# A change to a kernel

A Trainium2 kernel in Tile. Each change is traced through the code before it is run; then its result is given, and at the end why.

## The inputs

From the reference program:

~~~python
D_MODEL = 1024
BATCH = 1
SEQ = 1024
DEPTH = 1
GRID_W = 64
CTX_LEN = 256
HG_DK = 128
HG_WIDTH = D_MODEL // 2
HG_HEADS = HG_WIDTH // HG_DK
HG_CHUNK = 64
SC_WIDTH = D_MODEL // 4
SC_TAPS = 3
SG_WIDTH = D_MODEL // 4
SG_HEADS = 4
SG_HEAD_DIM = SG_WIDTH // SG_HEADS
SG_CHUNK = 128
MIX_WIDTH = HG_WIDTH + SC_WIDTH + SG_WIDTH
HG_STATE_COLS = 3 * HG_WIDTH
IN_COLS = 5 * HG_WIDTH + 3 * SC_WIDTH + 2 * SG_WIDTH
D_FF = 2816
N_MOD = 6
ALPHA = (2 * DEPTH) ** 0.25
BETA = (8 * DEPTH) ** -0.25
EPS = 1e-6
TINY = 1e-30
O_Q = 3 * HG_WIDTH
O_G = 4 * HG_WIDTH
O_SC = 5 * HG_WIDTH
O_SG = O_SC + 3 * SC_WIDTH
F32 = jnp.float32
_first_inputs = first_inputs
_narrow_inputs = first_inputs
D_RWKV = 512
HEAD_SIZE = 64
N_RWKV_HEADS = D_RWKV // HEAD_SIZE
D_CONV = D_MODEL - D_RWKV
CONV_WIDTH = 31
D_DECAY_LORA = 64
D_AAA_LORA = 64
D_GATE_LORA = 128
D_FF_2 = 4 * D_MODEL
RMS_EPS = 1e-6
GN_EPS = 64e-5
LN_EPS = 1e-5
D_IN = D_RWKV_IN + 2 * D_CONV
HEAD_DIM = 64
SB_HEADS = 8
def setup_inputs(seed=0):
    out = dict(first_inputs(seed))
    for name, value in second_inputs(seed + 1).items():
        if name != "x":
            out[name + "_2"] = value
    for name, value in third_inputs(seed + 2).items():
        if name != "x":
            out[name + "_3"] = value
    return out
def setup_inputs(seed=0):
    import zlib
    import numpy as np
    out = dict(_drawn_inputs(seed))
    spreads = {}
    factors = {'c_3': 3.293,
     'w_ada_3': 3.169,
     'b_ada_3': 8.0,
     'norm_g_3': 8.0,
     'w_in_3': 3.057,
     'sinks_3': 8.0,
     'w_out_3': 3.113,
     'final_g_3': 5.638}
    for name, (base, spread) in spreads.items():
        noise = np.random.default_rng([zlib.crc32(name.encode()), seed]).standard_normal(out[name].shape)
        drawn = base * np.exp(spread * noise) if base else spread * noise
        out[name] = jnp.asarray(drawn.astype(out[name].dtype))
    for name, factor in factors.items():
        out[name] = (out[name] * factor).astype(out[name].dtype)
    return out
~~~

## The kernel

This version passes the check below. Parts that the changes do not touch are left out, as marked.

~~~python
import math
from contextlib import ExitStack, nullcontext
import concourse.bass as bass
import concourse.tile as tile
from concourse import mybir
F32 = mybir.dt.float32
F32R = mybir.dt.float32r
I32 = mybir.dt.int32
ACT = mybir.ActivationFunctionType
ALU = mybir.AluOpType
AX = mybir.AxisListType
PSUM = bass.MemoryType.PSUM
# ... lines 13 to 26 left out
def f32(ap):
    return ap.bitcast(F32)
class Kern:
    def __init__(self, ctx, tc, a, out):
        self.ctx, self.tc, self.nc, self.a, self.out = ctx, tc, tc.nc, a, out
        self.raws = {}
        self.const = ctx.enter_context(tc.tile_pool(name="const", bufs=1, reuse_waits="tile"))
        self.wp = ctx.enter_context(tc.tile_pool(name="wp", bufs=1, reuse_waits="tile"))
        dr = ctx.enter_context(tc.tile_pool(name="dram", bufs=1, space=DRAM))
        self.mixd = dr.tile([1024, 1024], F32, name="mixd")
        self.xd = dr.tile([1024, 1024], F32, name="xd")
        self.rowd = dr.tile([3, 1024], F32, name="rowd")
        self.xt1d = dr.tile([1024, 1024], F32, name="xt1d")
        self.xta = ctx.enter_context(tc.tile_pool(name="xta", bufs=8))
        self.open_xtb()
# ... lines 42 to 51 stand in the diff
        nc.vector.memset(self.ident, 1.0)
        nc.gpsimd.affine_select(out=self.ident, in_=self.ident, pattern=[[1, 128]], base=0,
# ... lines 54 to 70 left out
        res, base, at = {}, 0, 0
# ... lines 72 to 95 left out
    def split(self, raw, hl, low=None):
        nc = self.nc
        nc.scalar.copy(hl[:, 0], raw)
# ... lines 99 to 105 stand in the diff
        self.nc.sync.dma_start(out=raw, in_=w[:, c0:c0 + 128].rearrange("(k p) c -> p k c", p=128))
        return raw
# ... lines 108 to 111 left out
        raw = self.raws.pop((w.tensor.name, c0), None)
        if raw is None:
            raw = self.raw_a(w, c0)
        hl = self.hl_tile()
        self.split(raw.rearrange("p k c -> p (k c)"), hl, low)
        return hl
    def w_b(self, w, r0, nk, c0, n, scale=None, hl=None, low=None):
        raw = self.wp.tile([128, nk, n], F32, tag="raw", name="raw", bufs=2)
        self.nc.sync.dma_start(out=raw, in_=w[r0:r0 + 128 * nk, c0:c0 + n].rearrange("(k p) c -> p k c", p=128))
        if scale is not None:
            self.nc.gpsimd.tensor_tensor(out=raw, in0=raw, in1=scale[:, None, :].to_broadcast([128, nk, n]), op=ALU.mult)
        if hl is None:
            hl = self.hl_tile()
        self.split(raw.rearrange("p k c -> p (k c)"), hl[:, :, :nk * n], low)
        return hl
    def mm3(self, ps, terms, after=None):
# ... lines 128 to 134 left out
    def proj_a(self, ps, hl, xt, after=None):
        self.mm3(ps, [(hl[:, 0, k * 128:(k + 1) * 128], hl[:, 1, k * 128:(k + 1) * 128],
                       xt[k][:, 0], xt[k][:, 1]) for k in range(8)], after)
    def terms_b(self, xt, t, hls, nk, n, k0=0):
        r = []
        for i, hl in enumerate(hls):
            for j in range(nk):
                k = k0 + i * nk + j
                r.append((xt[k][:, 0, t * 128:(t + 1) * 128], xt[k][:, 1, t * 128:(t + 1) * 128],
# ... lines 144 to 158 left out
    def ln_apply(self, out, x, mv):
        self.nc.vector.tensor_scalar(out=out, in0=x, scalar1=mv[:, 0:1], scalar2=mv[:, 1:2],
                                     op0=ALU.subtract, op1=ALU.mult)
    def ln_affine(self, x, g, b, pool):
        nc = self.nc
        mv = self.ln_stats(x, pool, LN_EPS_1)
        nc.vector.scalar_tensor_tensor(out=x, in0=x, scalar=mv[:, 0:1], in1=g, op0=ALU.subtract, op1=ALU.mult)
        nc.vector.scalar_tensor_tensor(out=x, in0=x, scalar=mv[:, 1:2], in1=b, op0=ALU.mult, op1=ALU.add)
    def ln_apply_act(self, out, x, mv, pool):
        nc = self.nc
        nb = pool.tile([128, 1], F32, tag="nb", name="nb", bufs=4)
        nc.gpsimd.tensor_tensor(out=nb, in0=mv[:, 0:1], in1=mv[:, 1:2], op=ALU.mult)
        nc.gpsimd.tensor_scalar(out=nb, in0=nb, scalar1=-1.0, scalar2=1.0, op0=ALU.mult, op1=ALU.mult)
        nc.scalar.activation(out=out, in_=x, func=ACT.Identity, scale=mv[:, 1:2], bias=nb)
    def to_cm(self, tiles, kb, psum, n=4, tag="sm"):
        ps = psum.tile([128, 512], F32, tag=tag, name="tps")
# ... lines 175 to 177 left out
    def put(self, dst, src, scale, bias, tmp, low=None):
# ... lines 179 to 181 left out
        (low or nc.gpsimd).tensor_tensor(out=dst[:, 1], in0=tmp, in1=f32(dst[:, 0]), op=ALU.subtract)
    def put_plain(self, dst, ps):
        nc = self.nc
        nc.scalar.copy(dst[:, 0], ps)
        nc.vector.tensor_tensor(out=dst[:, 1], in0=ps, in1=f32(dst[:, 0]), op=ALU.subtract)
    def put_scaled(self, dst, ps, scale):
        nc = self.nc
        nc.scalar.activation(out=dst[:, 0], in_=ps, func=ACT.Identity, scale=scale)
        nc.vector.scalar_tensor_tensor(out=dst[:, 1], in0=ps, scalar=scale, in1=f32(dst[:, 0]),
                                       op0=ALU.mult, op1=ALU.subtract)
# ... lines 192 to 199 left out
        ps = psum.tile([128, 512], F32, tag="sm", name="ps")
# ... lines 201 to 203 left out
    def ada_rows(self, pool, psum, beside):
        nc, a = self.nc, self.a
        mod = pool.tile([2, 2048], F32, name="mod")
        acc = [psum.tile([128, 512], F32, tag="mm", name="aps") for _ in range(4)]
# ... lines 208 to 212 left out
        for k in range(8):
            ws = [f32(x.tile([128, 2, 512], F32R, tag="xt", name="adaw")).rearrange("p x t -> p (x t)") for x in (self.xta, self.xtb)]
            for h in range(2):
                for c in ([slice(0, 512), slice(512, 1024)] if k == 0 else [slice(0, 1024)]):
# ... lines 217 to 232 left out
        ps = psum.tile([128, 512], F32, tag="sm", name="ps")
        for j in range(4):
            c = slice(j * 512, (j + 1) * 512)
# ... lines 236 to 286 left out
    def norm_load(self, src, t0, n, pool, bufs, after=None):
# ... lines 288 to 335 left out
    def gla_ctx(self, pool, spool, psum, xtc, vc):
# ... lines 337 to 343 left out
                ps = psum.tile([128, 512], F32, tag="mm", name="mps")
# ... lines 345 to 349 left out
        m, tf, tb, at = 1, f[0], f[1], 0
        while m <= 64:
            if m == 1:
                nf, nb = t2
            else:
                n = 512 // m
                nf, nb = f[0][:, at:at + n], f[1][:, at:at + n]
# ... lines 357 to 385 left out
        after = iter([a for a, n in zip(anchors, BESIDE) for _ in range(n)])
# ... lines 387 to 394 left out
                ps = psum.tile([128, 512], F32, tag="mm", name="mps")
# ... lines 396 to 402 left out
        hl = self.w_a(w, 1536 + h * 128)
        for hf in range(2):
            ps = psum.tile([128, 512], F32, tag="mm", name="mps")
# ... lines 406 to 410 left out
    def gla_head(self, h, f, k, q, pool, psum, v, s0, hg):
        nc = self.nc
        qq = pool.tile([128, 2, 1024], F32, tag="qq", name="qq", bufs=1)
        qb, qf = qq[:, 0], qq[:, 1]
# ... lines 415 to 430 left out
        m, tf, tb, at = 1, f[0], f[1], 0
        big = None
        while m <= 64:
# ... lines 434 to 464 left out
            if m == 1:
                nf, nb = t2
            else:
                n = 512 // m
                nf, nb = f[0][:, at:at + n], f[1][:, at:at + n]
# ... lines 470 to 526 left out
            ps = psum.tile([128, 512], F32, tag="mm", name="mps")
            self.mm3(ps, self.terms_b(xts[t // 4], t % 4, hls, 2, 512))
            self.nc.vector.tensor_copy(v[t // 2][:, t % 2], ps)
    def project_g(self, xts, pool, psum, hg):
# ... lines 531 to 534 left out
        hls = [self.w_b(w, 256 * i, 2, 2048, 512, low=nc.vector if i % 2 else None) for i in range(4)]
        for t in range(8):
            ps = psum.tile([128, 512], F32, tag="mm", name="mps")
# ... lines 538 to 550 left out
        hl = self.w_a(w, 2816 + i * 128)
        for hf in range(2):
            next(rest, None)
            ps = psum.tile([128, 512], F32, tag="mm", name="mps")
            self.proj_a(ps, hl, xts[hf])
            nc.scalar.copy(gc[:, hf * 512:hf * 512 + 512], ps)
        hl = self.w_a(w, 3072 + i * 128)
        for hf in range(2):
            next(rest, None)
            ps = psum.tile([128, 512], F32, tag="mm", name="mps")
# ... lines 561 to 568 left out
        hl = self.w_a(w, 2560 + i * 128)
        for hf in range(2):
            next(rest, None)
            ps = psum.tile([128, 512], F32, tag="mm", name="mps")
# ... lines 573 to 576 left out
    def spatial_values(self, xts, pool, psum, anchors):
# ... lines 578 to 588 left out
        ps = psum.tile([128, 512], F32, tag="sm", name="ps")
        for g in range(4):
            nc.tensor.transpose(ps[:, g * 128:(g + 1) * 128], wraw[:, g], self.ident)
        wt = pool.tile([128, 4, 128], F32, tag="tot2", name="sgwt")
        nc.scalar.copy(wt, ps.rearrange("p (g t) -> p g t", g=4))
        vhs = [pool.tile([128, 4, 256], F32, tag="g", name="vh") for _ in range(2)]
        hls = [self.w_b(w, 512 * i, 4, 3584, 256) for i in range(2)]
        after = iter([a for a, n in zip(anchors, BESIDE) for _ in range(2 * n)])
        stats = pool.tile([128, 2, 32], F32, name="sgst")
        parts = []
        for t2 in range(4):
            ps = psum.tile([128, 512], F32, tag="mm", name="mps")
# ... lines 601 to 641 left out
    def mixers_1(self):
        nc, tc, a = self.nc, self.tc, self.a
        with ExitStack() as es:
# ... lines 645 to 647 left out
            vp = es.enter_context(tc.tile_pool(name="a_v", bufs=1, reuse_waits="tile"))
            v = [vp.tile([128, 2, 512], F32, tag="v", name="v", bufs=4) for _ in range(4)]
            with tc.tile_pool(name="a_s", bufs=1, reuse_waits="tile") as sp:
# ... lines 651 to 657 left out
                hls = self.weights_v()
# ... lines 659 to 688 left out
            with ExitStack() as es2:
                cp = es2.enter_context(tc.tile_pool(name="a_c", bufs=1, reuse_waits="tile"))
                xtc = [cp.tile([128, 2, 256], F32R, tag="xtc", name="xtc", bufs=8) for _ in range(8)]
                with tc.tile_pool(name="a_c1", bufs=1, reuse_waits="tile") as cp1:
# ... lines 693 to 699 left out
            gp = es.enter_context(tc.tile_pool(name="a_g", bufs=1, reuse_waits="tile"))
# ... lines 701 to 705 left out
            rest = self.ada_rest(gp, vp, psum)
            next(rest)
            vh, wt, bias = self.spatial_values(xts, gp, psum, anchors)
            mix = [self.short_conv(i, xts, gp, psum, rest) for i in range(2)]
            mix += self.spatial_mix(vh, wt, bias, gp, psum)
            hls = [self.w_a(a["w_in"][0], 3328 + pr * 128) for pr in range(2)]
# ... lines 712 to 715 left out
                    ps = psum.tile([128, 512], F32, tag="mm", name="mps")
# ... lines 717 to 735 left out
    def add_hidden(self, dst, src_ap):
        self.nc.scalar.copy(dst[:, 0], src_ap)
        self.nc.gpsimd.tensor_tensor(out=dst[:, 1], in0=src_ap, in1=f32(dst[:, 0]), op=ALU.subtract)
    def load_mixed(self, dst, k, c0, n, at=0):
        nc = self.nc
        hi, lo = dst[:, 0, at:at + n], dst[:, 1, at:at + n]
        m = self.mixd[k * 128:(k + 1) * 128, c0:c0 + n]
        nc.sync.dma_start(out=f32(lo), in_=m)
        nc.scalar.copy(hi, f32(lo))
        (nc.vector if k % 2 else nc.gpsimd).tensor_tensor(out=lo, in0=f32(lo), in1=f32(hi), op=ALU.subtract)
    def ffn_1(self, mts, psum, pes):
        nc, tc, a = self.nc, self.tc, self.a
        xs = self.open_x()
        with ExitStack() as es:
            p = es.enter_context(tc.tile_pool(name="b_p", bufs=1, reuse_waits="tile"))
            hls = [[], []]
            for ch in range(2):
                for i in range(4):
                    hl = p.tile([128, 2, 1024], F32R, tag="hlx", name="hlx", bufs=4) if ch else None
                    hls[ch].append(self.w_b(a["w_out"][0], 256 * i, 2, ch * 512, 512, hl=hl, low=nc.vector if i % 2 else None))
# ... lines 756 to 760 left out
            for t in range(8):
                x = xs[t]
                nc.sync.dma_start(out=x, in_=a["x"][0, t * 128:(t + 1) * 128, :])
                for ch in range(2):
                    c = slice(ch * 512, ch * 512 + 512)
                    ps = psum.tile([128, 512], F32, tag="mm", name="mps")
                    self.mm3(ps, self.terms_b(mts[t // 4], t % 4, hls[ch], 2, 512))
# ... lines 768 to 775 left out
                xh.append(y)
# ... lines 777 to 786 left out
        with ExitStack() as es:
# ... lines 788 to 801 left out
                    ps = psum.tile([128, 8, 64], F32, tag="mm", name="mps")
# ... lines 803 to 819 left out
                    ps = psum.tile([128, 512], F32, tag="mm", name="mps")
# ... lines 821 to 826 left out
            def down(g):
                for ch in range(2):
                    c = slice(ch * 512, ch * 512 + 512)
                    hl = self.w_b(a["ffn_down"][0], 256 * g, 2, ch * 512, 512, scale=gate[:, c])
                    for t in range(8):
                        ps = psum.tile([128, 512], F32, tag="sm", name="dps")
                        hs = [hid[2 * g, t // 4], hid[2 * g + 1, t // 4]]
                        self.mm3(ps, self.terms_b(hs, t % 4, [hl], 2, 512))
# ... lines 835 to 855 left out
            rows = [self.xtb.tile([128, 2, 512], F32R, tag="xt", name="row") for _ in range(3)]
# ... lines 857 to 859 left out
            hls = [[self.w_b(a["ffn_down"][0], 256 * g, 2, ch * 512, 512, scale=gate[:, ch * 512:ch * 512 + 512])
                    for g in (9, 10)] for ch in range(2)]
            self.load_ahead(a["w_in_2"][0], (12 * 128, 13 * 128))
            for t in range(8):
                x = xs[t]
                for ch in range(2):
                    c = slice(ch * 512, ch * 512 + 512)
                    ps = psum.tile([128, 512], F32, tag="sm", name="dps")
                    hs = [hid[j, t // 4] for j in range(18, 22)]
                    self.mm3(ps, self.terms_b(hs, t % 4, hls[ch], 2, 512))
                    nc.vector.tensor_tensor(out=x[:, c], in0=x[:, c], in1=ps, op=ALU.add)
                self.ln_affine(x, g2, b2, p)
                self.spill(x, t)
# ... lines 873 to 879 stand in the diff
            pes.close()
# ... lines 881 to 883 left out
    def open_half(self, hf, load=True, first=False):
        if first:
            self.xes = ExitStack()
        xp = self.xes.enter_context(self.tc.tile_pool(name=f"xp{hf}", bufs=4, side="right", reuse_waits="tile"))
# ... lines 888 to 898 left out
    def rms_cm(self, xs, hf, pool, psum, xts, put):
        nc = self.nc
        xh = []
        for t in range(4 * hf, 4 * hf + 4):
# ... lines 903 to 905 left out
            xh.append(y)
# ... lines 907 to 913 left out
    def put_half_2(self, xs, hf, psum, dsts):
        for kb in range(8):
            dst = dsts[kb] if dsts else self.xtb.tile([128, 2, 512], F32R, tag="xt", name="xt")
# ... lines 917 to 941 left out
    def masks_2(self, pool, tmp):
# ... lines 943 to 974 left out
        for b in (1, 2, 4, 8, 16):
            t = pool.tile([128, 32], F32, name=f"l32_{b}")
            nc.vector.tensor_tensor(out=t, in0=bd[2 * b], in1=bd[b], op=ALU.subtract)
            if b == 1:
                up = pool.tile([128, 32], F32, name="u32_1")
                lo = tmp.tile([128, 32], F32, name="u32_t")
                nc.vector.tensor_tensor(out=lo, in0=t, in1=low, op=ALU.mult)
                nc.vector.tensor_tensor(out=up, in0=t, in1=lo, op=ALU.subtract)
# ... lines 983 to 996 left out
    def parts(self, ps, hl, xt):
# ... lines 998 to 1006 left out
    def shift_mix(self, i, hf, xts, psum, out):
        nc = self.nc
        mu, mu1, last = self.c2["mu"][:, i:i + 1], self.mu1[:, i:i + 1], self.last[:, i:i + 1]
        hl = yield (self.a["w_in_2"][0], i * 128)
        out = out()
        ps = psum.tile([128, 512], F32, tag="mm", name="mps")
        yield from self.parts(ps, hl, xts[hf])
# ... lines 1014 to 1044 left out
    def rwkv_pre(self, g2, q, rkv, tw, lw, pool, psum):
# ... lines 1046 to 1058 left out
        ps = flat(new())
# ... lines 1060 to 1090 left out
        ps = flat(new())
# ... lines 1092 to 1094 left out
        kk = e("kk")
# ... lines 1096 to 1119 left out
        for b in range(2):
            for h in range(2):
                hp = slice(h * 64, h * 64 + 64)
# ... lines 1123 to 1133 left out
        ps = flat(new()).rearrange("p (t d) -> p t d", t=4)
# ... lines 1135 to 1143 left out
        for h in range(2):
            hp = slice(h * 64, h * 64 + 64)
# ... lines 1146 to 1151 left out
        ps = new()
        nc.tensor.matmul(flat(ps), lhsT=m2["b64"], rhs=flat(a1), start=True, stop=True)
# ... lines 1154 to 1158 left out
        ps = flat(new()).rearrange("p (b c d) -> p b c d", b=2, c=4)
# ... lines 1160 to 1167 left out
    def rwkv_chain(self, st, z, pool, psum):
# ... lines 1169 to 1171 left out
        yp = [psum.tile([128, 2, 2, 64], F32, tag="y", name="yp") for _ in range(2)]
        glv = gl.rearrange("p (b c) -> p b c", b=2)
        for c in range(4):
            pc = psum.tile([128, 3, 2, 64], F32, tag="ch", name="pc")
# ... lines 1176 to 1228 left out
        ps = psum.tile([128, 2, 2, 128], F32, tag="sm", name="ps")
# ... lines 1230 to 1284 left out
        ps = new()
# ... lines 1286 to 1293 left out
        ps = new()
# ... lines 1295 to 1311 left out
            ps = psum.tile([128, 512], F32, tag="mm", name="mps")
# ... lines 1313 to 1318 left out
            ps = psum.tile([128, 512], F32, tag="mm", name="mps")
# ... lines 1320 to 1345 left out
                ps = psum.tile([128, 512], F32, tag="mm", name="ps")
# ... lines 1347 to 1357 left out
                ps = psum.tile([128, 512], F32, tag="mm", name="tps")[:, :256]
# ... lines 1359 to 1369 left out
    def mixers_2(self, xt0, psum, late, es):
# ... lines 1371 to 1374 left out
        lo = es.enter_context(tc.tile_pool(name="r_lo", bufs=1, reuse_waits="tile"))
# ... lines 1376 to 1400 left out
        def out_part(hf, c0):
            yield None
            w = a["w_out_2"][0]
            if hf == 0:
                hls, xt = [(self.w_b(w, 512 * i, 4, c0, 256), 4) for i in range(2)], mts
            else:
                hls = [(self.w_b(w, 512, 4, c0, 256), 4), (self.w_b(w, 0, 2, c0, 256), 2)]
                xt = mts1[4:] + mts1[:2]
            for t in range(4):
                ps = psum.tile([128, 512], F32, tag="mm", name="mps")[:, :256]
# ... lines 1411 to 1428 left out
        P = [self.rwkv_proj(j % 2, j // 2, xts, lo, psum, projs[j]) for j in range(4)]
        L = [self.rwkv_lora(hf, xts, lo, psum, loras[hf]) for hf in range(2)]
        work = L[0] + P[0]
        def feed():
            ready, side, n = [], None, 0
            def ahead():
                if work:
                    g = work.pop(0)
                    if isinstance(g, tuple):
                        ready.append((g, None))
                        return ahead()
                    w = next(g)
                    ready.append((g, None if w is None else self.w_a(*w)))
            ahead()
            while ready:
                g, hl = ready.pop(0)
                if isinstance(g, tuple):
                    if g[0] == "beside":
                        side = g[1]
                    else:
                        for _ in side:
# ... lines 1450 to 1452 left out
                try:
                    g.send(hl)
                    while True:
                        n += 1
                        if side and n % SIDE == 0:
                            next(side, None)
# ... lines 1459 to 1479 left out
        def drive(streams, parts, ntaps):
# ... lines 1481 to 1484 left out
            while left:
                i = min(left, key=lambda i: (done[i] + 0.5) / streams[i][1])
# ... lines 1487 to 1493 left out
                if fed < int(at * parts):
                    with tc.issue_after(self.anchor()):
                        while fed < int(at * parts):
# ... lines 1497 to 1505 left out
        psum.bufs = {"mm": 2, "sm": 3, "ch": 1, "y": 2}
        r = es.enter_context(tc.tile_pool(name="r_p", bufs=1, reuse_waits="tile"))
        cv = ces.enter_context(tc.tile_pool(name="cv_p", bufs=1, reuse_waits="tile"))
        lw = lo.tile([128, 512], F32, name="lw")
        nc.sync.dma_start(out=lw[0:64], in_=a["w_decay_up_2"][0])
        nc.sync.dma_start(out=lw[64:128], in_=a["w_aaa_up_2"][0])
        lg = lo.tile([128, 512], F32, name="lg")
        nc.sync.dma_start(out=lg, in_=a["w_gate_up_2"][0])
        self.gs = [lo.tile([128, 8, 65], F32, name="G")]
        self.yfs = [lo.tile([128, 8, 64], F32, name=f"yf{i}") for i in range(2)]
# ... lines 1516 to 1519 left out
        self.halo = lo.tile([128, 4, 30], F32, name="halo")
        nc.gpsimd.memset(self.halo, 0.0)
        for g in range(2):
            z = r.tile([128, 2, 64], F32, tag="z", name="z", bufs=4)
            nc.gpsimd.memset(z, 0.0)
            zs.append(z)
# ... lines 1526 to 1533 left out
        for u in range(8):
            s = [(chain_post(u), STEPS[0])]
            if u < 7:
                s.append((pre(u + 1), STEPS[1]))
# ... lines 1538 to 1543 left out
    def ffn_2(self, mts, xs):
# ... lines 1545 to 1550 left out
        with ExitStack() as es:
# ... lines 1552 to 1555 left out
            hls = [self.w_b(a["w_out_2"][0], 256, 2, ch * 512, 512) for ch in range(2)]
            for t in range(4):
                for ch in range(2):
                    c = slice(ch * 512, ch * 512 + 512)
                    ps = psum.tile([128, 512], F32, tag="mm", name="mps")
                    self.mm3(ps, self.terms_b(mts[2:4], t, [hls[ch]], 2, 512))
                    nc.vector.tensor_tensor(out=xs[4 + t][:, c], in0=xs[4 + t][:, c], in1=ps, op=ALU.add)
            xts[1] = self.new_xts((0,))[0]
# ... lines 1564 to 1569 stand in the diff
                hl = self.w_a(a["w_ff1_2"][0], j * 128)
                for hf in range(2):
                    ps = psum.tile([128, 512], F32, tag="mm", name="mps")
# ... lines 1573 to 1579 left out
            def down(g):
                for ch in range(2):
                    c = slice(ch * 512, ch * 512 + 512)
                    hl = self.w_b(a["w_ff2_2"][0], 256 * g, 2, ch * 512, 512)
                    for t in range(8):
                        ps = psum.tile([128, 512], F32, tag="sm", name="dps")
                        hs = [hid[2 * g, t // 4], hid[2 * g + 1, t // 4]]
                        self.mm3(ps, self.terms_b(hs, t % 4, [hl], 2, 512))
                        nc.vector.tensor_tensor(out=xs[t][:, c], in0=xs[t][:, c], in1=ps, op=ALU.add)
            for j in range(32):
# ... lines 1590 to 1592 left out
                if j < 28:
                    next(rest, None)
            xta = self.new_xts((0,))[0]
            rows = [self.xtb.tile([128, 2, 512], F32R, tag="xt", name="row") for _ in range(2)]
            g, junk = [f32(r).rearrange("p x t -> p (x t)") for r in rows]
            nc.sync.dma_start(out=g, in_=a["norm_final_g_2"].unsqueeze(0).to_broadcast([128, 1024]))
            hls = [[self.w_b(a["w_ff2_2"][0], 256 * k, 2, ch * 512, 512,
                             hl=p.tile([128, 2, 1024], F32R, tag="hlx", name="hlx", bufs=2) if ch else None)
                    for k in (14, 15)] for ch in range(2)]
            self.load_ahead(a["w_in_3"][0], (0, 512))
            for t in range(8):
                x = xs[t]
                for ch in range(2):
                    c = slice(ch * 512, ch * 512 + 512)
                    ps = psum.tile([128, 512], F32, tag="sm", name="dps")
                    hs = [hid[j, t // 4] for j in range(28, 32)]
                    self.mm3(ps, self.terms_b(hs, t % 4, hls[ch], 2, 512))
                    nc.vector.tensor_tensor(out=x[:, c], in0=x[:, c], in1=ps, op=ALU.add)
                r = self.rms_stat(x, junk, p)
                nc.vector.scalar_tensor_tensor(out=x, in0=x, scalar=r, in1=g, op0=ALU.mult, op1=ALU.mult)
                self.spill(x, t)
# ... lines 1614 to 1619 stand in the diff
            pes.close()
            self.xes.close()
            return xtb
# ... lines 1623 to 1627 left out
    def modulation_3(self, pool, psum):
# ... lines 1629 to 1638 left out
        for q in range(6):
# ... lines 1640 to 1656 left out
            else:
                g = pool.tile([128, 512], F32, tag="adar", name="agate", bufs=3)[0:1]
                c = slice((q - 4) * 512, (q - 4) * 512 + 512)
# ... lines 1660 to 1665 left out
        nc.vector.scalar_tensor_tensor(out=self.scale3, in0=self.scale3, scalar=1.0, in1=c3["norm_g"],
# ... lines 1667 to 1675 stand in the diff
                hi = q[h][hs[h], c]
                nc.scalar.mul(hi, ps[hs[h]], 0.125)
                nc.vector.scalar_tensor_tensor(out=q[h][hs[1 - h], c], in0=ps[hs[h]], scalar=0.125, in1=f32(hi),
                                               op0=ALU.mult, op1=ALU.subtract)
# ... lines 1680 to 1688 stand in the diff
        return [(self.w_a(w, p * 128), put_q), (self.w_a(w, 512 + p * 128), put_k),
                (self.w_a(w, 1536 + p * 128), put_g)], (q, k, kl, sg)
    def cols_3(self, items, xts, psum, halves=(0, 1), after=None):
        for hf in halves:
            for hl, put in items:
                ps = psum.tile([128, 512], F32, tag="mm", name="mps")
                self.proj_a(ps, hl, xts[hf], after)
                put(ps, slice(hf * 512, hf * 512 + 512))
    def stick_pair(self, p, ops, v, opool, pool, psum, store, anchors):
        nc = self.nc
        q, k, kl, sg = ops
        for b in range(8):
# ... lines 1701 to 1722 stand in the diff
                                        compare_op=ALU.is_gt, fill=0.0)
                nc.gpsimd.memset(om[:, n:n + 1], 1.0)
# ... lines 1725 to 1730 stand in the diff
                    ps = psum.tile([128, 4, 128], F32, tag="tp", name="tps")
                    for i in range(m):
                        nc.tensor.transpose(ps[:, i], be[:, (s0 + i) * 128:(s0 + i + 1) * 128], self.ident)
# ... lines 1734 to 1742 stand in the diff
                nc.vector.tensor_tensor(out=y, in0=sg[:, c], in1=yp.rearrange("p b t -> p (b t)"), op=ALU.mult)
                store(p, b // 4, y)
    def window_setup(self, xts, pool, psum):
        nc, a = self.nc, self.a
        kk = [[pool.tile([128, 1024], F32R, name=f"swk{i}{x}") for x in range(2)] for i in range(2)]
        hl = self.w_a(a["w_in_3"][0], 2560)
        for hf in range(2):
            ps = psum.tile([128, 512], F32, tag="mm", name="mps")
            self.proj_a(ps, hl, xts[hf])
            c = slice(hf * 512, hf * 512 + 512)
            for g in range(2):
                src = ps[64 * g:64 * g + 64]
                for o in range(2):
                    hi, lo = [x[64 * o:64 * o + 64, c] for x in kk[g]]
                    nc.scalar.copy(hi, src)
                    nc.vector.tensor_tensor(out=lo, in0=src, in1=f32(hi), op=ALU.subtract)
        vt = pool.tile([128, 8, 128], F32, name="swv")
        hl = self.w_a(a["w_in_3"][0], 2688)
        for hf in range(2):
            ps = psum.tile([128, 512], F32, tag="mm", name="mps")
# ... lines 1763 to 1765 left out
            ps = psum.tile([128, 4, 128], F32, tag="tp", name="tps")
# ... lines 1767 to 1777 left out
        return kk, vt, rel, sink
    def window_pair(self, p, xts, kk, vt, rel, sink, pool, psum, store, ready, anchors):
        nc = self.nc
        q = [pool.tile([128, 1024], F32R, tag="swq", name="swq", bufs=4) for _ in range(2)]
        hs = (slice(0, 64), slice(64, 128))
        sg = pool.tile([128, 1024], F32, tag="swg", name="swg", bufs=1)
        def put_q(ps, c):
            for h in range(2):
                hi = q[h][hs[h], c]
                nc.scalar.mul(hi, ps[hs[h]], 0.125)
                nc.vector.scalar_tensor_tensor(out=q[h][hs[1 - h], c], in0=ps[hs[h]], scalar=0.125, in1=f32(hi),
                                               op0=ALU.mult, op1=ALU.subtract)
# ... lines 1790 to 1792 left out
        after = iter([a for a, n in zip(anchors, WIN) for _ in range(n)])
        for c0, put in ((2048, put_q), (2816, put_g)):
            self.cols_3([(self.w_a(self.a["w_in_3"][0], c0 + p * 128), put)], xts, psum, after=after)
# ... lines 1796 to 1799 left out
        for b in range(8):
            if b % 4 == 0:
                yp = psum.tile([128, 4, 128], F32, tag="y", name="yp")
            j0 = 128 if b == 0 else 0
            n = 256 - j0
            s0 = b * 128 - 128 + j0
# ... lines 1806 to 1816 stand in the diff
            sk = sink[:, 2 * p:2 * p + 2]
            nc.vector.tensor_tensor(out=st[:, 0], in0=st[:, 0], in1=sk, op=ALU.max)
            nc.vector.tensor_tensor(out=st[:, 1], in0=sk, in1=st[:, 0], op=ALU.subtract)
# ... lines 1820 to 1828 left out
            nb = n // 128
            ps = psum.tile([128, 2, 2, 128], F32, tag="tp", name="tps")
            for h in range(2):
                for i in range(nb):
                    nc.tensor.transpose(ps[:, h, i], pr[:, h, i * 128:(i + 1) * 128], self.ident)
# ... lines 1834 to 1842 stand in the diff
                y = pool.tile([128, 512], F32, tag="yo", name="yo", bufs=2)
                c = slice((b // 4) * 512, (b // 4) * 512 + 512)
                nc.vector.tensor_tensor(out=y, in0=sg[:, c], in1=yp.rearrange("p b t -> p (b t)"), op=ALU.mult)
                store(4 + p, b // 4, y)
        return anchors
    def mixers_3(self, xta, psum, late):
# ... lines 1849 to 1861 left out
        with ExitStack() as es:
# ... lines 1863 to 1866 left out
            psum.pool = es.enter_context(tc.tile_pool(name="s_ps", bufs=1, space=PSUM, reuse_waits="tile"))
            psum.bufs = {"mm": 2, "z": 3, "tp": 2, "y": 1}
            self.cols_3(items, xts, psum, (1,))
            p2 = es.enter_context(tc.tile_pool(name="s_q", bufs=1, reuse_waits="tile"))
            v = p2.tile([128, 8, 512], F32, name="v3")
            hls = [self.w_b(a["w_in_3"][0], 256 * i, 2, 1024, 512) for i in range(4)]
            for t in range(8):
                ps = psum.tile([128, 512], F32, tag="mm", name="mps")
                self.mm3(ps, self.terms_b(xts[t // 4], t % 4, hls, 2, 512))
                nc.scalar.copy(v[:, t], ps)
            anchors = []
# ... lines 1878 to 1894 left out
    def finish_3(self, mts, p, psum):
        nc, a = self.nc, self.a
        gate3, fg = [p.tile([128, 1024], F32, tag="swq", name="row", bufs=4) for _ in range(2)]
# ... lines 1898 to 1904 stand in the diff
            x = p.tile([128, 1024], F32, tag="xr", name="xr", bufs=3)
            nc.sync.dma_start(out=x, in_=self.xd[t * 128:(t + 1) * 128, :])
            ss = p.tile([128, 2], F32, tag="ss", name="ss", bufs=2)
            for ch in range(2):
                c = slice(ch * 512, ch * 512 + 512)
                ps = psum.tile([128, 512], F32, tag="mm", name="mps")
                self.mm3(ps, self.terms_b(mts[t // 4], t % 4, hls[ch], 2, 512))
# ... lines 1912 to 1914 left out
                nc.scalar.activation(out=tmp, in_=x[:, c], func=ACT.Square, accum_out=ss[:, ch:ch + 1])
# ... lines 1916 to 1918 left out
            for ch in range(2):
                c = slice(ch * 512, ch * 512 + 512)
                nc.vector.scalar_tensor_tensor(out=x[:, c], in0=x[:, c], scalar=r, in1=fg[:, c], op0=ALU.mult, op1=ALU.mult)
                if t == 7:
                    nc.sync.dma_start(out=self.out[0, t * 128:(t + 1) * 128, c], in_=x[:, c])
            if t < 7:
                nc.sync.dma_start(out=self.out[0, t * 128:(t + 1) * 128, :], in_=x)
class PoolTags:
    def __init__(self, pool, bufs):
        self.pool, self.bufs = pool, bufs
    def tile(self, shape, dtype, tag=None, name=None, bufs=None):
        kw = {}
        if tag is not None:
            kw["tag"] = tag
        b = bufs if bufs is not None else self.bufs.get(tag, 1)
        return self.pool.tile(shape, dtype, name=name, bufs=b, **kw)
# ... lines 1935 to 1940 left out
_INS = ["x", "c", "ctx", "c_ctx", "ada_w", "ada_b", "w_in", "hg_lb", "hg_norm_g", "sc_conv_w", "sg_ln_g", "sg_ln_b", "sg_w", "sg_b", "w_out", "ln1_g", "ln1_b", "ffn_up", "ffn_conv_w", "ffn_conv_b", "ffn_down", "ln2_g", "ln2_b", "norm_mix_g_2", "w_in_2", "shift_mu_2", "w0_2", "w_decay_up_2", "a0_2", "w_aaa_up_2", "w_gate_up_2", "k_k_2", "k_a_2", "r_k_2", "ln_x_g_2", "ln_x_b_2", "conv_w_2", "conv_b_2", "conv_ln_g_2", "conv_ln_b_2", "w_out_2", "norm_mlp_g_2", "w_ff1_2", "w_ff2_2", "norm_final_g_2", "c_3", "w_ada_3", "b_ada_3", "norm_g_3", "w_in_3", "sinks_3", "w_out_3", "final_g_3"]
# ... lines 1942 to 1961 left out
~~~

## The check

Each version is built for the chip and then run in the instruction-level simulator with its race detector on. The run must end, and the outputs must be finite and agree with the reference within bounds. A version can fail by a data race, a semaphore race, a deadlock, NaN or inf, wrong values, a read of memory that it has not written, or a refusal by the build. The simulator fills memory that was never written with NaN and refuses most reads of bytes that still belong to an earlier tile. Tile gives a tile its slot at its first write; tiles of one tag take their slots in the order in which the code first writes them, while other ready work may be reordered; a deadlock over slots is found when the kernel is built. The race detector takes semaphore waits and drains, with what follows from them, as order. Queue order serves between TensorE's matmuls and transposes, except in the row-tile case below; on another engine it does not order a compute instruction's write after an earlier compute instruction's read, whatever the distance. It also counts as data races, when nothing orders them, two engines on one PSUM bank and 32-partition quadrant, reads included; two matmuls from different row tiles of one tiling mode into one bank and quadrant; and two Pool instructions in which different Q7 cores both read or both write the same 16 partitions, the cores being counted from each operand's start partition. A wait on an engine's compute instruction covers its earlier compute instructions. Most reads of SBUF or PSUM bytes last written under another tensor's name are refused, padding included.

## Change 1, to the kernel above

~~~diff
--- before.py
+++ after.py
@@ -42,10 +42,13 @@
     def open_xtb(self, side="right"):
         self.xtes = ExitStack()
         self.xtb = self.xtes.enter_context(self.tc.tile_pool(name="xtb", bufs=8, side=side, reuse_waits="tile"))
-        self.hln, self.hlc = 4, 3
+        self.more_hl(self.xtb if side == "right" else None)
+    def more_hl(self, pool):
+        self.hlp = pool
+        self.hln, self.hlc = (4, 3) if pool else (3, 2)
     def close_xtb(self):
         self.xtes.close()
-        self.hln, self.hlc = 3, 2
+        self.more_hl(None)
     def constants(self):
         nc, p = self.nc, self.const
         self.ident = p.tile([128, 128], F32, name="ident")
@@ -99,7 +102,7 @@
         (low or nc.gpsimd).tensor_tensor(out=hl[:, 1], in0=raw, in1=f32(hl[:, 0]), op=ALU.subtract)
     def hl_tile(self):
         self.hlc = (self.hlc + 1) % self.hln
-        pool, bufs = (self.xtb, 1) if self.hlc == 3 else (self.wp, 3)
+        pool, bufs = (self.hlp, 1) if self.hlc == 3 else (self.wp, 3)
         return pool.tile([128, 2, 1024], F32R, tag="hl", name="hl", bufs=bufs)
     def raw_a(self, w, c0):
         raw = self.wp.tile([128, 8, 128], F32, tag="raw", name="raw", bufs=2)
@@ -873,7 +876,7 @@
                 self.rms_scale(x, junk, p)
                 if t == 3:
                     self.put_half_2(xs[:4], 0, psum, xta)
-        self.hln, self.hlc = 3, 2
+        self.more_hl(None)
         def late(more):
             self.put_half_2(xs[4:], 1, psum, None)
             more()
@@ -1564,6 +1567,7 @@
             self.rms_cm(xs, 1, p, psum, xts, put)
         with ExitStack() as es:
             p = es.enter_context(tc.tile_pool(name="f2_p", bufs=1, reuse_waits="tile"))
+            self.more_hl(p)
             hid = {}
             rest = self.modulation_3(p, psum)
             def up(j):
@@ -1614,6 +1618,7 @@
                 self.rms_scale(x, junk, p)
                 if t == 3:
                     self.put_half_3(xs[:4], psum, xta, "mm", p)
+            self.more_hl(None)
         def late(pool):
             xtb = self.new_xts((1,))[0]
             self.put_half_3(xs[4:], psum, xtb, "sm", pool)
@@ -1667,9 +1672,9 @@
                                        op0=ALU.add, op1=ALU.mult)
     def stick_items(self, p, pool):
         nc, w = self.nc, self.a["w_in_3"][0]
-        tile = lambda n: pool.tile([128, 1024], F32R, tag="qk", name=n, bufs=10)
+        tile = lambda n: pool.tile([128, 1024], F32R, tag="qk", name=n, bufs=12)
         hs = (slice(0, 64), slice(64, 128))
-        q, k, kl = [tile(f"q{h}") for h in range(2)], [tile(f"k{h}") for h in range(2)], tile("kl")
+        q, k, kl = [[tile(f"{n}{h}") for h in range(2)] for n in ("q", "k", "kl")]
         sg = pool.tile([128, 1024], F32, tag="sg", name="sg", bufs=1)
         def put_q(ps, c):
             for h in range(2):
@@ -1680,9 +1685,11 @@
         def put_k(ps, c):
             for h in range(2):
                 hi = k[h][hs[h], c]
+                lo = kl[h][hs[h], c]
                 nc.scalar.copy(hi, ps[hs[h]])
-                nc.vector.tensor_tensor(out=kl[hs[h], c], in0=ps[hs[h]], in1=f32(hi), op=ALU.subtract)
+                nc.vector.tensor_tensor(out=lo, in0=ps[hs[h]], in1=f32(hi), op=ALU.subtract)
                 nc.gpsimd.tensor_copy(k[h][hs[1 - h], c], f32(hi))
+                nc.gpsimd.tensor_copy(kl[h][hs[1 - h], c], f32(lo))
         def put_g(ps, c):
             nc.scalar.activation(out=sg[:, c], in_=ps, func=ACT.Sigmoid)
             nc.vector.tensor_tensor(out=sg[:, c], in0=sg[:, c], in1=ps, op=ALU.mult)
@@ -1701,22 +1708,21 @@
             if b % 4 == 0:
                 yp = psum.tile([128, 4, 128], F32, tag="y", name="yp")
             n = (b + 1) * 128
+            qb, d = slice(b * 128, b * 128 + 128), slice(b * 128, n)
+            bes = []
             for h in range(2):
-                hp = slice(h * 64, h * 64 + 64)
-                be = pool.tile([128, 1024], F32, tag="be", name="be", bufs=3)
+                be = pool.tile([128, 1024], F32, tag="be", name="be", bufs=4)
                 om = pool.tile([128, 1025], F32, tag="om", name="om", bufs=2)
-                qb = slice(b * 128, b * 128 + 128)
                 s0 = 0
                 while s0 < n:
                     m = n - s0 if n - s0 <= 512 else 512 if n - s0 >= 768 else 384
                     s = slice(s0, s0 + m)
                     ps = psum.tile([128, 512], F32, tag="z", name="zps")[:, :m]
                     nc.tensor.matmul(ps, lhsT=q[h][:, qb], rhs=k[h][:, s], start=True, stop=False)
-                    nc.tensor.matmul(ps, lhsT=q[h][hp, qb], rhs=kl[hp, s], start=False, stop=True)
+                    nc.tensor.matmul(ps, lhsT=q[h][:, qb], rhs=kl[h][:, s], start=False, stop=True)
                     nc.scalar.activation(out=om[:, s], in_=ps, func=ACT.Sigmoid, scale=-1.0)
                     nc.scalar.activation(out=be[:, s], in_=ps, func=ACT.Sigmoid)
                     s0 += m
-                d = slice(b * 128, n)
                 nc.gpsimd.affine_select(out=om[:, d], in_=om[:, d], pattern=[[-1, 128]], base=0, channel_multiplier=1,
                                         compare_op=ALU.is_gt, fill=1.0)
                 nc.gpsimd.affine_select(out=be[:, d], in_=be[:, d], pattern=[[-1, 128]], base=0, channel_multiplier=1,
@@ -1725,6 +1731,9 @@
                 rev = om[:, 0:n][:, ::-1]
                 nc.vector.tensor_tensor_scan(out=rev, data0=rev, data1=rev, initial=1.0, op0=ALU.mult, op1=ALU.bypass)
                 nc.vector.tensor_tensor(out=be[:, 0:n], in0=be[:, 0:n], in1=om[:, 1:n + 1], op=ALU.mult)
+                bes.append(be)
+            wts = []
+            for be in bes:
                 wt = pool.tile([128, 8, 128], F32, tag="wt", name="wt", bufs=3)
                 for s0 in range(0, b + 1, 4):
                     m = min(4, b + 1 - s0)
@@ -1734,9 +1743,12 @@
                     if s0 == 0:
                         anchors.append(self.anchor())
                     (nc.scalar.copy if s0 else nc.vector.tensor_copy)(wt[:, s0:s0 + m], ps[:, :m])
-                hc = (2 * p + h) * 64
-                for i in range(b + 1):
-                    nc.tensor.matmul(yp[hp, b % 4], lhsT=v[:, i, hc:hc + 64], rhs=wt[:, i], start=(i == 0), stop=(i == b))
+                wts.append(wt)
+            for i in range(b + 1):
+                for h in range(2):
+                    hc = (2 * p + h) * 64
+                    nc.tensor.matmul(yp[h * 64:h * 64 + 64, b % 4], lhsT=v[:, i, hc:hc + 64], rhs=wts[h][:, i],
+                                     start=(i == 0), stop=(i == b))
             if b % 4 == 3:
                 y = opool.tile([128, 512], F32, tag="yo", name="yo", bufs=2)
                 c = slice((b // 4) * 512, (b // 4) * 512 + 512)
@@ -1806,11 +1818,10 @@
             pr = pool.tile([128, 2, 256], F32, tag="pr", name="pr", bufs=3)
             st = pool.tile([128, 4, 2], F32, tag="swst", name="swst", bufs=3)
             for h in range(2):
-                hp = slice(h * 64, h * 64 + 64)
                 ps = psum.tile([128, 512], F32, tag="z", name="zps")
                 qb, ks = slice(b * 128, b * 128 + 128), slice(s0, s0 + n)
                 nc.tensor.matmul(ps[:, :n], lhsT=q[h][:, qb], rhs=kk[g][0][:, ks], start=True, stop=False)
-                nc.tensor.matmul(ps[:, :n], lhsT=q[h][hp, qb], rhs=kk[g][1][hp, ks], start=False, stop=True)
+                nc.tensor.matmul(ps[:, :n], lhsT=q[h][:, qb], rhs=kk[g][1][:, ks], start=False, stop=True)
                 nc.vector.scalar_tensor_tensor(out=pr[:, h, :n], in0=rel[:, j0:], scalar=-(2.0 ** -(2 * p + h + 1)), in1=ps[:, :n],
                                                op0=ALU.mult, op1=ALU.add)
             nc.vector.tensor_reduce(out=st[:, 0], in_=pr[:, :, :n], axis=AX.X, op=ALU.max)
@@ -1834,9 +1845,9 @@
             anchors.append(self.anchor())
             pt = pool.tile([128, 2, 2, 128], F32, tag="pt", name="pt", bufs=2)
             nc.scalar.copy(pt[:, :, :nb], ps[:, :, :nb])
-            for h in range(2):
-                hp = slice(h * 64, h * 64 + 64)
-                for i in range(nb):
+            for i in range(nb):
+                for h in range(2):
+                    hp = slice(h * 64, h * 64 + 64)
                     nc.tensor.matmul(yp[hp, b % 4], lhsT=vt[:, s0 // 128 + i, g * 64:g * 64 + 64], rhs=pt[:, h, i],
                                      start=(i == 0), stop=(i == nb - 1))
             if b % 4 == 3:
@@ -1898,7 +1909,7 @@
         nc.sync.dma_start(out=gate3, in_=self.rowd[2:3, :].to_broadcast([128, 1024]))
         nc.sync.dma_start(out=fg, in_=a["final_g_3"].unsqueeze(0).to_broadcast([128, 1024]))
         hls = [[self.w_b(a["w_out_3"][0], 256 * i, 2, ch * 512, 512,
-                         hl=p.tile([128, 2, 1024], F32R, tag="hlx", name="hlx", bufs=4) if ch else None,
+                         hl=p.tile([128, 2, 1024], F32R, tag="hlx", name="hlx", bufs=5) if ch or i == 3 else None,
                          low=nc.vector if i % 2 else None)
                 for i in range(4)] for ch in range(2)]
         for t in range(8):
~~~

### Trace

1. The hunks in order.
- `open_xtb`/`close_xtb`: new `more_hl(pool)` sets `hlp`, with `(hln, hlc)` = (4, 3) for a pool and (3, 2) for None. A `side` other than "right" now gives None.
- `hl_tile`: the fourth slot comes from `self.hlp`, not `self.xtb`; tag `hl`.
- `ffn_1`: the same reset through `more_hl(None)`.
- `ffn_2`: `more_hl(p)` at the start of `f2_p`, `more_hl(None)` at its end.
- `stick_items`: `kl` becomes two tiles; tag `qk` 10 to 12; an added Pool copy.
- `stick_pair`: low product over 128 rows; `be` 3 to 4; the loop over `h` split in three; the `yp` matmuls run i outer, h inner.
- `window_pair`: low product over 128 rows; the `yp` order swapped likewise.
- `finish_3`: `hlx` 4 to 5, used also for ch 0, i 3.

2. Slot rotation. With (4, 3) the calls give `hlc` 0, 1, 2, 3: three from `wp` (`bufs=3`) and one from `hlp` (`bufs=1`). With (3, 2) they give 0, 1, 2, 0, all from `wp`. `hlc == 3` cannot occur with `hlp` None, so no None is called as a pool. The price is that only three hl tiles can be live after `more_hl(None)`.

3. Stage 1 under the new rule. The constructor calls `self.open_xtb()`, side "right", so (4, 3) with `xtb`. `project_g` holds four `w_b` results at once, and `ffn_1` holds four in `hls[0]` (the rest in `hlx`) and four in its closing `hls`. All fit in 3 + 1. The reset before `late` is the old one renamed. No change here.

4. `ffn_2`. Before `more_hl(p)` the printed list `hls = [... for ch in range(2)]` needs two slots, which 3 cover. Inside, `up` and `down` each take one at a time, and the closing list takes two from the rotation plus two `hlx`. The slot in `f2_p` is 128 x 2 x 1024 fp32, 8 KiB per partition; the total of that pool cannot be formed from the printed lines. `more_hl(None)` stands before the `ExitStack` ends, and `load_ahead` appears to hold raw tiles only (`raws`), so no `p` tile is handed on. The state left behind is (3, 2).

5. Low product in `stick_pair`. `q[h]` holds hi in rows `hs[h]` and lo in `hs[1 - h]`; `k[h]` holds the hi part in both halves. Rows `hs[h]` of `kl[h]` are written by the VectorE subtract, and rows `hs[1 - h]` by `nc.gpsimd.tensor_copy(kl[h][hs[1 - h], c], f32(lo))`, for both column halves c. The K=128 matmul then gives qhi·klo + qlo·klo: the former term plus a small correct one. All rows are written before the read, and Tile orders the copy behind the subtract. GpSimd touches only SBUF here. Values hold.

6. Tag counts there. Six `qk` tiles per pair make 12 for two pairs, as 5 made 10. `be`: both heads' tiles live until their transposes, two of four. `wt`: two of three live. `om` is dead after the multiply, so two slots suffice. `bes` is built before any transpose, and no scan needs a transpose of its own block. No cycle.

7. `yp` order. Does alternating h with `start=(i == 0)` wipe a partial sum? Head 0 writes partitions 0-63, quadrants 0 and 1; head 1 writes 64-127, quadrants 2 and 3. The Trainium skill's PSUM page limits the `first_mm` clear to the bank and the quadrants written, and calls groups in different quadrants independent. For b = 0 there is one i, two closed groups; for b = 7 eight trips alternate without touching each other's bits. Contraction is the full 128 rows, so row tiles do not differ. Block b + 1 uses other columns after the older group has finished. The suspicion closes; `window_pair` closes the same way with nb = 1 or 2.

8. `window_pair` low product. `window_setup` writes `x[64 * o:64 * o + 64, c]` for o = 0 and 1, hi and lo alike, so `kk[g][1]` is filled on 128 rows. Closed.

9. `finish_3`. ch 0 takes i = 0, 1, 2 from the rotation, three slots of `wp`; i = 3 and the four of ch 1 take `hlx`, five of five. That fits a state of (3, 2), which the hunk seems written for. It raises a question: does every other four-tile user in stage 3 run with four slots?

10. `mixers_3` has an unaltered line: `hls = [self.w_b(a["w_in_3"][0], 256 * i, 2, 1024, 512) for i in range(4)]`. There is no `hl=` argument, so all four go through `hl_tile`. For t = 0 to 7, `terms_b(xts[t // 4], t % 4, hls, 2, 512)` reads all four into one accumulation.

11. Which state holds there? The last printed setting is `more_hl(None)` at the end of `f2_p`. An `open_xtb()` on the right could restore four. `late` allocates half 1 with `new_xts((1,))`, apparently in `xtb`, then closes `self.xes`, whose `xp` pools lie on the right. A right-side `xtb` opened over them could not outlive that close, and after it the half-1 tiles are live until the v loop reads `xts[1]`. The later call of `open_xtb` and the head of `mixers_3` are left out; nothing printed restores (4, 3). Formerly `open_xtb` gave four whatever the side.

12. With (3, 2), by hand: the four calls draw four successive `wp` slots out of three, so the fourth tile reuses the slot of one of these lists' own first tile, `hls[0]`. The first write of `hls[3]` (`nc.scalar.copy(hl[:, 0], raw)`) waits for the release of `hls[0]`. That release follows its last reader, the t = 7 matmuls. The t = 0 accumulation needs `hls[3]`, and t = 7 comes behind it through the two-slot `mm` PSUM tag. The copy waits for t = 7, which waits for the copy: a cycle on any schedule, found when the kernel is built.

13. Weighing. The products, the quadrants and the `qk`, `be` and `hlx` counts close. Space in `f2_p` and stage 3 cannot be totalled. The v projection in `mixers_3` needs four hl tiles where the printed settings leave three, and no order escapes it; the only reservation is an unprinted `open_xtb`. The forecast is a deadlock over the `hl` slots at build.

Verdict before the run: it deadlocks (chance of passing: 20 in 100).

### Result

The version deadlocked.

~~~text
DeadlockException: Deadlock detected!
Tile hl_23756 (needed by I-23757, InstTensorCopy from kernel.py::101) is waiting for a slot of tag 'hl' (without tag= or offset=, a tile's tag is its name) of pool 'wp' (bufs=3); all of that tag's slots are held by hl_23741, hl_23746, hl_23751.
Tile raw_24459 (needed by I-24460, InstDMACopy from kernel.py::109) is waiting for a slot of tag 'raw' (without tag= or offset=, a tile's tag is its name) of pool 'wp' (bufs=2); all of that tag's slots are held by raw_23754, raw_24454.
Tile mps_23811 (needed by I-23812, InstMatmult from kernel.py::135) is waiting for a slot of tag 'mm' of pool 's_ps' (bufs=2); all of that tag's slots are held by mps_23759, mps_23785.
Tile wt_24039 (needed by I-24043, InstTensorCopy from kernel.py::1745) is waiting for a slot of tag 'wt' (without tag= or offset=, a tile's tag is its name) of pool 's_q' (bufs=3); all of that tag's slots are held by wt_23996, wt_24000, wt_24034.
Tile tps_24083 (needed by I-24084, InstMatmult from kernel.py::1742) is waiting for a slot of tag 'tp' of pool 's_ps' (bufs=2); all of that tag's slots are held by tps_24040, tps_24077.
Tile be_24167 (needed by I-24173, InstActivation from kernel.py::1724) is waiting for a slot of tag 'be' (without tag= or offset=, a tile's tag is its name) of pool 's_q' (bufs=4); all of that tag's slots are held by be_24062, be_24094, be_24108, be_24148.
Tile zps_24223 (needed by I-24224, InstMatmult from kernel.py::1721) is waiting for a slot of tag 'z' of pool 's_ps' (bufs=3); all of that tag's slots are held by zps_24169, zps_24174, zps_24218.
Tile om_24236 (needed by I-24251, InstMemset from kernel.py::1730) is waiting for a slot of tag 'om' (without tag= or offset=, a tile's tag is its name) of pool 's_q' (bufs=2); all of that tag's slots are held by om_24168, om_24217.
If the tiles on a line above must be live at the same time, raise bufs= for their tag or give some of them another tag.
[cut]
~~~

## Trying a fix

Step 12 found this cycle: `hl_23756`, first written at line 101, is `hls[3]`, and the three `wp` holders `hl_23741`, `hl_23746` and `hl_23751` are `hls[0]` to `hls[2]`. Two 256-column passes need only two live tiles each, without another slot's space.

~~~diff
--- before.py
+++ after.py
@@ -1881,9 +1881,11 @@
             p2 = es.enter_context(tc.tile_pool(name="s_q", bufs=1, reuse_waits="tile"))
             v = p2.tile([128, 8, 512], F32, name="v3")
-            hls = [self.w_b(a["w_in_3"][0], 256 * i, 2, 1024, 512) for i in range(4)]
-            for t in range(8):
-                ps = psum.tile([128, 512], F32, tag="mm", name="mps")
-                self.mm3(ps, self.terms_b(xts[t // 4], t % 4, hls, 2, 512))
-                nc.scalar.copy(v[:, t], ps)
+            for ch in range(2):
+                c = slice(ch * 256, ch * 256 + 256)
+                hls = [self.w_b(a["w_in_3"][0], 512 * i, 4, 1024 + ch * 256, 256) for i in range(2)]
+                for t in range(8):
+                    ps = psum.tile([128, 512], F32, tag="mm", name="mps")[:, :256]
+                    self.mm3(ps, self.terms_b(xts[t // 4], t % 4, hls, 4, 256))
+                    nc.scalar.copy(v[:, t, c], ps)
             anchors = []
             for i in range(4):
~~~

Each pass holds two hl tiles of 4 x 256 columns, so three slots suffice; the second pass reuses a slot only after the first pass has read it. The same eight row blocks are summed, and both passes fill all 512 columns of `v`. No tile or pool grows. The risks are a second slot cycle behind this one, and the space of `s_q`, whose 12 `qk` and 4 `be` slots cannot be totalled from the printed lines. Chance of passing: 77 in 100.

The patched version passed the check.

The run confirms that two live hl tiles for each pass end the deadlock and that space and values hold; the patched version was not run on a chip. The patch cures the fault and keeps the whole change. It gives up the single 512-column pass: 16 accumulations replace 8. The forecast's "`s_q`, whose 12 `qk`" is false: `stick_items` takes the `qk` tiles of every pair from `s_p`, not from `s_q`.

## Why change 1 failed

The rule, that a tile waits until a slot of its tag is released, is stated by the message. A list read whole by each accumulation of a loop, where the accumulations outnumber their PSUM slots, therefore needs as many slots as it has tiles drawn from the rotation. Before the change `open_xtb` set (4, 3) whatever the side, so the v projection had a fourth slot, in `xtb`. Now `more_hl(None)` at the end of `f2_p` sets (3, 2), and all four tiles are asked of the three slots of `wp`. The later call of `open_xtb` is left out: the fourth slot of old is inferred from the pass of the earlier kernel, and its absence now from the message.

On a chip. The build stops while the instructions are being ordered, so no program exists and nothing reaches a chip.

The trace in hindsight. The forecast was right, and step 12 decided it. Step 11 rested on left-out lines (the later call of `open_xtb`, the head of `mixers_3`) and inferred that nothing restored (4, 3); the result settles that doubt, as the waiting tile is asked of `wp` with bufs=3. Steps 4 and 13 left space open; the message is about slots, and the patched version, which enlarges no pool, passed.

To carry over. When a change moves or withdraws the pool behind one slot of a rotating tile tag, count for each list that stays live through an accumulation loop how many of its tiles the rotation must supply in the state then in force.
